# Pool-mixer phase re-ordered by an explicit step plan, with the first FFN's last sum of squares kept in its own tile and a shorter rstd computation

A Trainium2 kernel in Tile, reviewed for correctness before it was run.

## The reference

~~~python
import jax, jax.numpy as jnp
from jax import lax
import numpy as np
D_MODEL = 1024
BATCH = 1
SEQ = 512
DEPTH = 2
DEC_BATCH = 8
DEC_SEQ = 1
PAST_LEN = 2048
PAGE_SIZE = 128
N_A_LAYERS = DEPTH // 2
N_B_LAYERS = DEPTH - N_A_LAYERS
POOL_WINDOWS = (2, 4, 8, 16)
N_POOL_GROUPS = len(POOL_WINDOWS)
POOL_GROUP = D_MODEL // N_POOL_GROUPS
POOL_BUF = max(POOL_WINDOWS) - 1
HEAD_DIM = 64
N_HEADS = D_MODEL // HEAD_DIM
N_KV_HEADS = 4
GROUP = N_HEADS // N_KV_HEADS
KV_DIM = N_KV_HEADS * HEAD_DIM
WINDOW = 128
BLOCK = WINDOW
ROT_DIM = HEAD_DIM // 4
ROPE_THETA = 500000.0
D_FF = 2816
EPS = 1e-5
kernel_name = 'yoco_pool_swa_sink_macaron_step'
def _rmsnorm(x, g):
    xf = x.astype(jnp.float32)
    y = xf * lax.rsqrt(jnp.mean(xf * xf, axis=-1, keepdims=True) + EPS)
    return (y * g.astype(jnp.float32)).astype(x.dtype)
def _swiglu(x, wg, wu, wd):
    return (jax.nn.silu(x @ wg) * (x @ wu)) @ wd
def _rope(x, pos):
    half = ROT_DIM // 2
    inv = jnp.power(ROPE_THETA, -jnp.arange(half, dtype=jnp.float32) * (2.0 / ROT_DIM))
    ang = pos.astype(jnp.float32)[:, None] * inv[None, :]
    shp = (1, ang.shape[0]) + (1,) * (x.ndim - 3) + (half,)
    cos = jnp.cos(ang).reshape(shp)
    sin = jnp.sin(ang).reshape(shp)
    xf = x.astype(jnp.float32)
    x1 = xf[..., :half]
    x2 = xf[..., half:ROT_DIM]
    out = jnp.concatenate([x1 * cos - x2 * sin, x2 * cos + x1 * sin, xf[..., ROT_DIM:]], axis=-1)
    return out.astype(x.dtype)
def _pool_mixer(u, buf, pos0, w_pool, scale):
    B, T, D = u.shape
    ext_raw = jnp.concatenate([buf.astype(u.dtype), u], axis=1)
    ext = ext_raw.astype(jnp.float32)
    cs = jnp.concatenate([jnp.zeros((B, 1, D), jnp.float32), jnp.cumsum(ext, axis=1)], axis=1)
    end = cs[:, POOL_BUF + 1:POOL_BUF + 1 + T]
    pos = pos0 + jnp.arange(T)
    means = []
    for gi, w in enumerate(POOL_WINDOWS):
        c0, c1 = gi * POOL_GROUP, (gi + 1) * POOL_GROUP
        start = cs[:, POOL_BUF + 1 - w:POOL_BUF + 1 - w + T, c0:c1]
        cnt = jnp.minimum(w, pos + 1).astype(jnp.float32)[None, :, None]
        means.append((end[..., c0:c1] - start) / cnt)
    pooled = jnp.concatenate(means, axis=-1)
    diff = (pooled - u.astype(jnp.float32)).reshape(B, T, N_POOL_GROUPS, POOL_GROUP)
    mixed = jnp.einsum('btgc,gcd->btgd', diff, w_pool.astype(jnp.float32)).reshape(B, T, D)
    out = (mixed * scale.astype(jnp.float32)).astype(u.dtype)
    return out, ext_raw[:, -POOL_BUF:]
def _sink_attention(q, k, v, mask, sinks):
    s = jnp.einsum('bnqkgd,bnskd->bnkgqs', q.astype(jnp.float32), k.astype(jnp.float32)) * (HEAD_DIM ** -0.5)
    s = jnp.where(mask[None, :, None, None], s, -jnp.inf)
    sink = sinks.astype(jnp.float32).reshape(1, 1, N_KV_HEADS, GROUP, 1, 1)
    m = jnp.maximum(jnp.max(s, axis=-1, keepdims=True), sink)
    p = jnp.exp(s - m)
    denom = jnp.sum(p, axis=-1, keepdims=True) + jnp.exp(sink - m)
    return jnp.einsum('bnkgqs,bnskd->bnqkgd', p / denom, v.astype(jnp.float32))
def _window_attention(q, kk, vv, wb, pos0, sinks):
    B, T = q.shape[0], q.shape[1]
    qpos = pos0 + jnp.arange(T)
    kpos = pos0 - wb + jnp.arange(wb + T)
    if T % BLOCK == 0 and wb == BLOCK:
        nb = T // BLOCK
        qb = q.reshape(B, nb, BLOCK, N_KV_HEADS, GROUP, HEAD_DIM)
        kb = jnp.concatenate([kk[:, :T].reshape(B, nb, BLOCK, N_KV_HEADS, HEAD_DIM),
                              kk[:, wb:].reshape(B, nb, BLOCK, N_KV_HEADS, HEAD_DIM)], axis=2)
        vb = jnp.concatenate([vv[:, :T].reshape(B, nb, BLOCK, N_KV_HEADS, HEAD_DIM),
                              vv[:, wb:].reshape(B, nb, BLOCK, N_KV_HEADS, HEAD_DIM)], axis=2)
        qp = qpos.reshape(nb, BLOCK)
        kp = jnp.concatenate([kpos[:T].reshape(nb, BLOCK), kpos[wb:].reshape(nb, BLOCK)], axis=1)
    else:
        qb, kb, vb = q[:, None], kk[:, None], vv[:, None]
        qp, kp = qpos[None], kpos[None]
    d = qp[:, :, None] - kp[:, None, :]
    mask = (d >= 0) & (d < WINDOW) & (kp[:, None, :] >= 0)
    o = _sink_attention(qb, kb, vb, mask, sinks)
    return o.reshape(B, T, N_HEADS * HEAD_DIM).astype(q.dtype)
def _trunk(x, pos0, pool_bufs, k_buf, v_buf, norm_g, ffn_w_gate, ffn_w_up, ffn_w_down, pool_w,
           pool_scale, kv_norm_g, w_kv, w_q, w_o, attn_sinks, final_norm_g):
    B, T, _ = x.shape
    pos = pos0 + jnp.arange(T)
    wb = k_buf.shape[1]
    new_pool = []
    kk = vv = None
    for l in range(DEPTH):
        if l == N_A_LAYERS:
            kv = _rmsnorm(x, kv_norm_g) @ w_kv
            k_new = _rope(kv[..., :KV_DIM].reshape(B, T, N_KV_HEADS, HEAD_DIM), pos)
            v_new = kv[..., KV_DIM:].reshape(B, T, N_KV_HEADS, HEAD_DIM)
            kk = jnp.concatenate([k_buf.astype(k_new.dtype), k_new], axis=1)
            vv = jnp.concatenate([v_buf.astype(v_new.dtype), v_new], axis=1)
        x = x + 0.5 * _swiglu(_rmsnorm(x, norm_g[l, 0]), ffn_w_gate[l, 0], ffn_w_up[l, 0], ffn_w_down[l, 0])
        h = _rmsnorm(x, norm_g[l, 1])
        if l < N_A_LAYERS:
            out, nbuf = _pool_mixer(h, pool_bufs[l], pos0, pool_w[l], pool_scale[l])
            new_pool.append(nbuf)
        else:
            j = l - N_A_LAYERS
            q = _rope((h @ w_q[j]).reshape(B, T, N_KV_HEADS, GROUP, HEAD_DIM), pos)
            out = _window_attention(q, kk, vv, wb, pos0, attn_sinks[j]) @ w_o[j]
        x = x + out
        x = x + 0.5 * _swiglu(_rmsnorm(x, norm_g[l, 2]), ffn_w_gate[l, 1], ffn_w_up[l, 1], ffn_w_down[l, 1])
    y = _rmsnorm(x, final_norm_g)
    return y, jnp.stack(new_pool, axis=0), kk[:, -wb:], vv[:, -wb:]
def setup_inputs(seed: int = 0) -> dict:
    key = jax.random.key(seed)
    ks = jax.random.split(key, 20)
    f32 = jnp.float32
    wb = min(WINDOW, PAST_LEN)
    nrm = lambda k, s, sc: jax.random.normal(k, s, f32) * sc
    return {
        'x_prompt': nrm(ks[0], (BATCH, SEQ, D_MODEL), 1.0),
        'x_sample': nrm(ks[1], (DEC_BATCH, DEC_SEQ, D_MODEL), 1.0),
        'state_pool': nrm(ks[2], (N_A_LAYERS, DEC_BATCH, POOL_BUF, D_MODEL), 1.0),
        'cache_k_win': nrm(ks[3], (DEC_BATCH, wb, N_KV_HEADS, HEAD_DIM), 1.0),
        'cache_v_win': nrm(ks[4], (DEC_BATCH, wb, N_KV_HEADS, HEAD_DIM), 1.0),
        'norm_g': 1.0 + nrm(ks[5], (DEPTH, 3, D_MODEL), 0.05),
        'ffn_w_gate': nrm(ks[6], (DEPTH, 2, D_MODEL, D_FF), D_MODEL ** -0.5),
        'ffn_w_up': nrm(ks[7], (DEPTH, 2, D_MODEL, D_FF), D_MODEL ** -0.5),
        'ffn_w_down': nrm(ks[8], (DEPTH, 2, D_FF, D_MODEL), D_FF ** -0.5),
        'pool_w': nrm(ks[9], (N_A_LAYERS, N_POOL_GROUPS, POOL_GROUP, POOL_GROUP), POOL_GROUP ** -0.5),
        'pool_scale': 1.0 + nrm(ks[10], (N_A_LAYERS, D_MODEL), 0.1),
        'kv_norm_g': 1.0 + nrm(ks[11], (D_MODEL,), 0.05),
        'w_kv': nrm(ks[12], (D_MODEL, 2 * KV_DIM), D_MODEL ** -0.5),
        'w_q': nrm(ks[13], (N_B_LAYERS, D_MODEL, N_HEADS * HEAD_DIM), D_MODEL ** -0.5),
        'w_o': nrm(ks[14], (N_B_LAYERS, N_HEADS * HEAD_DIM, D_MODEL), (N_HEADS * HEAD_DIM) ** -0.5),
        'attn_sinks': nrm(ks[15], (N_B_LAYERS, N_HEADS), 0.5),
        'final_norm_g': 1.0 + nrm(ks[16], (D_MODEL,), 0.05),
    }
def reference(x_prompt, x_sample, state_pool, cache_k_win, cache_v_win, norm_g, ffn_w_gate, ffn_w_up,
              ffn_w_down, pool_w, pool_scale, kv_norm_g, w_kv, w_q, w_o, attn_sinks, final_norm_g):
    Bp = x_prompt.shape[0]
    pool0 = jnp.zeros((N_A_LAYERS, Bp, POOL_BUF, D_MODEL), x_prompt.dtype)
    kbuf0 = jnp.zeros((Bp, WINDOW, N_KV_HEADS, HEAD_DIM), x_prompt.dtype)
    y_prompt, pool_prompt, k_win_prompt, v_win_prompt = _trunk(
        x_prompt, 0, pool0, kbuf0, kbuf0, norm_g, ffn_w_gate, ffn_w_up, ffn_w_down, pool_w,
        pool_scale, kv_norm_g, w_kv, w_q, w_o, attn_sinks, final_norm_g)
    y_sample, pool_sample, k_win_sample, v_win_sample = _trunk(
        x_sample, PAST_LEN, state_pool, cache_k_win, cache_v_win, norm_g, ffn_w_gate, ffn_w_up,
        ffn_w_down, pool_w, pool_scale, kv_norm_g, w_kv, w_q, w_o, attn_sinks, final_norm_g)
    return (y_prompt, y_sample, pool_prompt, pool_sample, k_win_prompt, v_win_prompt, k_win_sample, v_win_sample)
_drawn_inputs = setup_inputs
def setup_inputs(seed=0):
    import zlib
    import numpy as np
    out = dict(_drawn_inputs(seed))
    spreads = {}
    factors = {'attn_sinks': 8.0}
    for name, (base, spread) in spreads.items():
        noise = np.random.default_rng([zlib.crc32(name.encode()), seed]).standard_normal(out[name].shape)
        drawn = base * np.exp(spread * noise) if base else spread * noise
        out[name] = __import__('jax').numpy.asarray(drawn.astype(out[name].dtype))
    for name, factor in factors.items():
        out[name] = (out[name] * factor).astype(out[name].dtype)
    return out
~~~

## The kernel before

This version passed the check below.

Parts that the change does not touch are left out, as marked.

~~~python
import math
from contextlib import ExitStack
import numpy as np
import concourse.bass as bass
import concourse.tile as tile
from concourse import mybir
from concourse.masks import make_identity
from concourse._compat import with_exitstack
F32 = mybir.dt.float32
F32R = mybir.dt.float32r
I32 = mybir.dt.int32
AF = mybir.ActivationFunctionType
ALU = mybir.AluOpType
AX = mybir.AxisListType
P = 128
D = 1024
KT = 8
FF = 2816
SP = 512
NS = 8
TOK = SP + NS
TW = TOK + NS
H = TOK // 2
PARTS = (8, 8, 6)
NH = 3
FIRST = 264
NPL = (4, 3, 2, 3)
HD = 64
NB = SP // P
WINS = (2, 4, 8, 16)
EPS = 1e-5
PAST = 2048
NEG = -1.0e30
C_MASK = 0
C_COS = C_MASK + 512
C_SIN = C_COS + TOK
C_SEL = C_SIN + TOK
C_AB = C_SEL + 32
C_CG = C_AB + 2
C_SG = C_CG + TOK
C_END = C_SG + TOK
B_G = 0
B_S = 512
B_T = 520
B_W = 776
PLAN = """
S0 L0 q11 z1 X0 C0 S1 S2 q12 X1 X2 e5 T0 C1 q13 e6 t0 T1 S3 z2 C2 X3 V0 t1 q14 z3 v0 S4 X4
C3 T2 V1 C4 t2 q15 v1 e7 S5 X5 S6 T3 V2 11 r1 t3 X6 T4 t4 V3 v2 C5 v3 10 C6 S7 T5 z4 X7 T6
V4 t5 C7 t6 V5 v4 S8 S9 X8 X9 v5 T7 C8 z5 S10 C9 h0 X10 h1 t7 z6 V6 z7 v6 T8 V7 12 13 v7 t8
S11 h2 X11 C10 T9 C11 h3 S12 V8 20 T10 X12 t9 v8 t10 V9 v9 S13 30 X13 T11 V10 40 C12 S14 h4
41 v10 s3 s1 s4 t11 s0 X14 C13 s2 T12 V11 o0 v11 S15 C14 T13 t12 h5 X15 t13 s5 V12 v12 o1
C15 T14 o2 V13 o3 t14 v13 h6 T15 t15 o4 V14 o5 v14 V15 v15 s6 h7 s7 o6 o7
"""
ON_ACT = (0, 2, 1, 0, 2, 0, 2, 1, 0, 0, 0, 2, 1, 1, 0, 1)
def shape_constants():
# ... lines 56 to 60 left out
    c[:, C_MASK + 256 : C_MASK + 512] = np.where(ok, 0.0, NEG)
    pos = np.concatenate([np.arange(SP), np.full(NS, PAST)]).astype(np.float32)
    inv = np.power(500000.0, -np.arange(8) * (2.0 / 16)).astype(np.float32)
    ang = (inv[:, None] * pos[None, :]).astype(np.float32).astype(np.float64)
# ... lines 65 to 71 left out
    for h in range(0, P, 16):
# ... lines 73 to 75 left out
        c[h + 8 : h + 16, C_SG : C_SG + TOK] = sin
    for gi, w in enumerate(WINS):
        for b in range(NS):
            for r in range(15 - (w - 1), 15):
                c[b * 15 + r, C_SEL + gi * NS + b] = 1.0
    c[:, C_AB] = 1.0
    c[120:, C_AB] = 0.0
    c[120:, C_AB + 1] = 1.0
    band = np.zeros((P, 4, B_W), np.float32)
    t = np.arange(P)[:, None]
    u = np.arange(256)[None, :]
    for gi, w in enumerate(WINS):
        win = (u >= t) & (u < t + w)
        band[:, gi, B_G + 128 : B_G + 384] = np.where(win, 1.0 / w, 0.0) - (u == t)
        cnt = np.minimum(w, u + 1).astype(np.float32)
        band[:, gi, B_T : B_T + 256] = np.where(win, 1.0 / cnt, 0.0) - (u == t)
        for b in range(NS):
            band[112 + b, gi, B_S + b] = 1.0 / w - 1.0
            band[120 + b, gi, B_S + b] = 1.0 / w
    return c, band
def rows(raw):
    return raw.rearrange("p k c -> p (k c)").rearrange("p (r k c) -> p r k c", r=2, k=KT)
class Weights:
    def __init__(self, nc, rawp, splp, chunks_ahead, ahead):
        self.nc, self.rawp, self.splp = nc, rawp, splp
        self.ca, self.ahead = chunks_ahead, ahead
        self.chunks, self.items = [], []
        self.nl = self.na = self.ns = self.ng = 0
        self.late = None
        self.stop = 10**9
        self.pin = lambda ins: ins
    def chunk(self, *dmas):
        self.chunks.append([list(dmas), None, None])
# ... lines 109 to 111 left out
    def home(self, ch, view, dst):
        self.items.append([ch, view, dst])
    def last(self):
        if self.late is not None:
            self.piece(*self.late)
# ... lines 117 to 121 left out
    def begin(self, n):
        c = self.chunks[self.nl]
        if c[1] is None:
            c[1] = self.rawp.tile([P, KT, 256], F32, tag="raw", name=f"raw{self.nl}")
# ... lines 126 to 134 left out
    def sums(self, ch, again):
# ... lines 136 to 138 left out
        def loaded(raw):
            s1 = self.splp.tile([P, 4, P], F32, tag="S", name="S", bufs=4)
# ... lines 141 to 144 left out
        self.chunks[ch][2] = loaded
        def s2(raw):
            V.tensor_tensor(blk(raw, 1, 1), blk(raw, 1, 1), tmp[1], op=ALU.add)
            return blk(raw, 1, 1)
        def s4(raw):
            V.tensor_tensor(blk(raw, 1, 2), blk(raw, 1, 2), blk(raw, 1, 1), op=ALU.add)
            return blk(raw, 1, 2)
# ... lines 152 to 159 left out
    def _split(self, i):
        nc = self.nc
        while self.ns <= min(i, len(self.items) - 1):
# ... lines 163 to 170 left out
            else:
                wh = self.splp.tile([P, 4, P], F32R, tag="wh", name="wh")
                wl = self.splp.tile([P, 4, P], F32R, tag="wl", name="wl")
# ... lines 174 to 185 left out
    def get(self):
# ... lines 187 to 189 left out
        return w
    def prefetch(self):
        self._split(min(self.ng - 1 + self.ahead, self.stop))
@with_exitstack
def yoco_step(ctx, tc, ins, outs):
# ... lines 195 to 198 left out
    V, S, T = nc.vector, nc.scalar, nc.tensor
    cp = ctx.enter_context(tc.tile_pool(name="cp", bufs=1))
    big = ctx.enter_context(tc.tile_pool(name="big", bufs=8))
    rawp = ctx.enter_context(tc.tile_pool(name="rawp", bufs=3))
    splp = ctx.enter_context(tc.tile_pool(name="splp", bufs=6))
    psp = ctx.enter_context(tc.tile_pool(name="psp", bufs=4, space=bass.MemoryType.PSUM))
    cnt = [0]
    def duo():
        cnt[0] += 1
        return psp.tile([P, 2, 512], F32, tag="ps", name=f"ps{cnt[0]}")
    def ps():
        return duo()[:, 0, :]
    def pair(tags, shape, dtype=F32R):
        return tuple(big.tile(shape, dtype, tag=t, name=t) for t in tags)
    XX, TT, HH = ("xh", "xl"), ("th", "tl"), ("hh", "hl")
# ... lines 214 to 216 left out
    def seq(ins):
        return later(ins) if ordered[0] else ins
    def split(dst, src, scale=None):
        hi, lo = dst
        if scale is None:
# ... lines 222 to 227 left out
    def seq(ins):
        return later(ins) if ordered[0] else ins
    def split(dst, src, scale=None):
        hi, lo = dst
        if scale is None:
# ... lines 233 to 239 left out
    W = Weights(nc, rawp, splp, 2, 5)
# ... lines 241 to 318 left out
    for g in range(2):
        for c in range(2):
            half = lambda raw: raw.rearrange("p k c -> p (k c)").rearrange("p (k c) -> p k c", k=4)
            ch = W.chunk(
                *[
                    ld(
                        lambda raw, e=e: half(raw)[e * 64 : (e + 1) * 64],
                        wo5[e, :, g, :, c * 512 : (c + 1) * 512],
                    )
# ... lines 328 to 330 left out
            for m in range(4):
                W.piece(ch, lambda raw, m=m: half(raw)[:, :, m * P : (m + 1) * P])
    plan_ffn(1, 1)
    ident = cp.tile([P, P], F32, name="ident")
    make_identity(nc, ident)
    ones = cp.tile([P, P], F32, name="ones")
    V.memset(ones, 1.0)
    eps = cp.tile([P, 1], F32, name="eps")
    nc.gpsimd.memset(eps, EPS)
    acc = cp.tile([P, TW], F32, name="acc")
    V.memset(acc[:, TOK:], 0.0)
    x = [cp.tile([P, TOK], F32, name=f"x{k}") for k in range(KT)]
    gT = cp.tile([P, 72], F32, name="gT")
    def gcol(n, k):
        return gT[:, n * 8 + k : n * 8 + k + 1]
    N_KV, N_FIN, N_PS = 6, 7, 8
    r_tok = cp.tile([P, 8], F32, name="r_tok")
    R = cp.tile([P, TOK], F32, name="R")
# ... lines 349 to 352 left out
    def square(k, pool, tag, order=lambda ins: ins):
        sq = pool.tile([P, TOK], F32, tag=tag, name="sq", bufs=1 if tag == "rp0" else 2)
        order(S.activation(sq, x[k], AF.Square))
        if k == 0:
            order(V.tensor_copy(acc[:, :TOK], sq))
        else:
            order(V.tensor_tensor(acc[:, :TOK], acc[:, :TOK], sq, op=ALU.add))
    pss_ = [None]
    nsb = [4]
    def rstd_tok(tiles=(0, P, 2 * P, 3 * P, 400)):
        pss_[0] = duo()
        pss = pss_[0][:, 0, :]
        nt = len(tiles)
        for t, lo in enumerate(tiles):
            seq(T.matmul(pss[:, t : t + 1], acc[:, lo : lo + P], ones[:, 0:1], start=True, stop=True))
        v, y, t_ = (cp.tile([P, 7], F32, tag=n, name=n)[:, :nt] for n in ("nv", "ny", "nt"))
        later(V.tensor_scalar(v, pss[:, :nt], 1.0 / D, EPS, op0=ALU.mult, op1=ALU.add))
        seq(V.tensor_scalar(y.bitcast(I32), v.bitcast(I32), 1, None, op0=ALU.arith_shift_right))
        seq(V.tensor_scalar(y.bitcast(I32), y.bitcast(I32), -1.0, float(0x5F3759DF), op0=ALU.mult, op1=ALU.add))
        for it in range(3):
            seq(V.tensor_tensor(t_, y, y, op=ALU.mult))
            seq(V.scalar_tensor_tensor(t_, t_, -0.5, v, op0=ALU.mult, op1=ALU.mult))
            o = r_tok[:, :nt] if it == 2 else y
            seq(V.scalar_tensor_tensor(o, t_, 1.5, y, op0=ALU.add, op1=ALU.mult))
    def rstd_samples():
        pr2 = pss_[0][:, 0, 8 : 8 + NS]
        seq(T.matmul(pr2, r_tok[:, 4:5].broadcast_to([P, P]), ident[:, 112:120], start=True, stop=True))
        seq(S.copy(R[:, SP:], pr2))
    def rstd_all():
        pr, pr2 = pss_[0][:, 1, :], pss_[0][:, 0, 8 : 8 + NS]
        for t in range(4):
            T.matmul(
                pr[:, t * P : (t + 1) * P], r_tok[:, t : t + 1].broadcast_to([P, P]), ident, start=True, stop=True
            )
        T.matmul(pr2, r_tok[:, 4:5].broadcast_to([P, P]), ident[:, 112:120], start=True, stop=True)
        S.copy(R[:, :SP], pr)
        S.copy(R[:, SP:], pr2)
    def terms(w, xx):
        return ((w[0], xx[0]), (w[0], xx[1]), (w[1], xx[0]))
    def mm(w, kk, mov, banks, first, last, halves=(0, 1), pin=seq):
        for i, (a, b) in enumerate(terms(w, mov)):
            for hf in halves:
                ins = T.matmul(
                    banks[:, hf, :H],
                    a[:, kk, :],
                    hcols(b, hf),
                    start=(first and i == 0),
                    stop=(last and i == 2),
                )
                pin(ins)
    def mm_tile(mov, banks, prefetch=True):
        nk = len(mov)
        n = (nk + 1) // 2
        for k0, k1 in ((0, n), (n, nk)):
            w = W.get()
            if prefetch:
                W.prefetch()
            for k in range(k0, k1):
                mm(w, k - k0, mov[k], banks, k == 0, k == nk - 1)
    def product(mov, bank, more=False):
        w = W.get()
        W.prefetch()
        for kk in range(4):
            for i, (a, b) in enumerate(terms(w, mov[kk])):
                T.matmul(
                    bank[:, :H],
                    a[:, kk, :],
                    b,
                    start=(not more and kk == 0 and i == 0),
                    stop=(kk == 3 and i == 2),
                    skip_group_check=more,
                )
    def hidden(g, hs):
        hp = pair(hs.tags, [P, TOK])
        split(hp, g)
        hs.append(hp)
    class Hidden(list):
        def __init__(self, tags):
            self.tags = tags
    copied, there = [], [False]
    def known():
        there[0] = True
        while copied:
            copied.pop(0)()
    def plain_tile(tmp, mov, hs, hooks):
        pg, pu = duo(), duo()
# ... lines 439 to 447 left out
    def plain_end(tmp, pg, pu, hs):
        g = tmp.tile([P, TOK], F32, tag="g", name="g")
        t = tmp.tile([P, TOK], F32, tag="t", name="t")
# ... lines 451 to 468 left out
    def strassen_tile(tmp, xx, tt, hs):
        B = lambda src, ks, hf: [tuple(hcols(z, hf) for z in src[k]) for k in ks]
        lo, up = range(4), range(4, 8)
        g = tmp.tile([P, TOK], F32, tag="g", name="g")
        t = tmp.tile([P, TOK], F32, tag="t", name="t")
        sa = tmp.tile([P, TOK], F32, tag="sa", name="sa")
        sb = tmp.tile([P, H], F32, tag="sb", name="sb", bufs=nsb[0])
# ... lines 476 to 496 left out
    def sums(tmp, n, tt):
        for k in range(4):
            xa = tmp.tile([P, TOK], F32, tag="sa", name="xa")
            xb = tmp.tile([P, TOK], F32, tag="sa", name="xb")
            for kk, xn in ((k, xa), (k + 4, xb)):
                S.activation(xn, x[kk], AF.Copy, scale=gcol(n, kk))
            t12 = tmp.tile([P, TOK], F32, tag="sb", name="t12", bufs=nsb[0])
            t34 = tmp.tile([P, TOK], F32, tag="sb", name="t34", bufs=nsb[0])
# ... lines 505 to 512 left out
            V.scalar_tensor_tensor(t4, t2, -1.0, b21, op0=ALU.mult, op1=ALU.subtract)
            tt[k + 4] = pair(TT, [P, TOK])
            split(tt[k + 4], t34)
            yield
    def ffn(fi, tmp, mov, hooks, tt, tags, after, before_last=None, first=None, by_parts=None, hold=False):
        j = 0
        for pi, n in enumerate(PARTS):
            last = pi == len(PARTS) - 1
            hs = Hidden(tags)
            for _ in range(n):
                if j == 0 and first is not None:
                    plain_end(tmp, *first, hs)
                elif j < NPL[fi]:
                    plain_tile(tmp, mov, hs, hooks)
                else:
                    while hooks:
                        hooks.pop(0)()
                    strassen_tile(tmp, mov, tt, hs)
                j += 1
                W.pin = lambda ins: ins
            nk = (n + 1) // 2
            rest = NH if last and by_parts is not None else 0
            def add(m, bank, hfs):
                c = slice(hfs[0] * H, (hfs[-1] + 1) * H)
                u = tmp.tile([P, TOK], F32, tag="sb", name="u", bufs=nsb[0])[:, c]
                parts = lambda z: z.rearrange("p (h c) -> p h c", c=H)
                pin = later if last and hold and m == KT - 1 else seq
                pin(V.tensor_tensor(parts(u), bank[:, hfs[0] : hfs[-1] + 1, :H], parts(R[:, c]), op=ALU.mult))
                pin(V.scalar_tensor_tensor(x[m][:, c], u, -0.5, x[m][:, c], op0=ALU.mult, op1=ALU.add))
            if last and hold:
                W.stop = W.ng + 2 * KT - 1
            banks = {m: duo() for m in (0, 1)}
            late = []
            for m in (0, 1):
                for k0, k1 in ((0, nk), (nk, n)):
                    w = W.get()
                    for k in range(k0, min(k1, n - 1)):
                        mm(w, k - k0, hs[k], banks[m], k == 0, False)
                    finish()
                late.append((w, m))
            for w, m in late:
                mm(w, n - 1 - nk, hs[n - 1], banks[m], False, True)
            W.prefetch()
            for m in range(KT - rest):
                if m > 1:
                    banks[m] = duo()
                    mm_tile(hs, banks[m])
                add(m, banks[m], (0, 1))
                if last:
                    if hold and m == KT - 1:
                        after(m)
                    if before_last is not None:
                        next(before_last, None)
                    if not hold or m < KT - 1:
                        after(m)
            if rest:
                for _ in range(2 * n):
                    W.get()
                by_parts(hs)
    def ff_pool():
        return tc.tile_pool(name="ff", bufs=2)
    def deferred(n, tmp, tag, tags, lst, w=TOK, hold=False):
        def f(k):
            z = pair(tags, [P, w])
            if hold and k == KT - 1:
                square(k, tmp, tag, later)
            split(tuple(a[:, :TOK] for a in z), x[k], gcol(n, k))
            lst.append(z)
            if not hold or k < KT - 1:
                square(k, tmp, tag)
        return f
    def start_hooks(tmp, n, tt, late, norm_tok=rstd_tok):
        steps = sums(tmp, n, tt)
        step = lambda: next(steps, None)
        there[0] = False
        none = lambda: None
        def norm():
            norm_tok()
            step()
        def norm_all():
            rstd_all()
            known()
        return [none] * late + [norm, none, norm_all] + [step] * 7
    mov1 = []
    with ff_pool() as tmp:
        xv = x_prompt[0].rearrange("(b p) c -> p b c", p=P)
        xt = {}
        def load_x(eng, c, b2):
            xt[c, b2] = big.tile([P, 2, 256], F32, tag=TT[b2], name="xt")
            later(eng.dma_start(xt[c, b2], xv[:, 2 * b2 : 2 * b2 + 2, c * 256 : (c + 1) * 256]))
        grow = tmp.tile([48, P], F32, tag="g", name="grow")
        grow2 = tmp.tile([24, P], F32, tag="g", name="grow2")
        later(nc.scalar.dma_start(grow, norm_g.rearrange("l n (k p) -> (l n k) p", p=P)))
        xs = [big.tile([NS, 512], F32, tag=t, name="xs") for t in HH]
# ... lines 607 to 611 left out
        warm = cp.tile([P, 1], F32, name="warm")
        later(S.activation(warm, ones[:, 0:1], AF.Square))
        for b2 in range(2):
            load_x(nc.scalar, 1, b2)
# ... lines 616 to 620 left out
        W.load(2)
        nc.gpsimd.dma_start(grow2[0:8, :], kv_norm_g.rearrange("(k p) -> k p", p=P))
        nc.gpsimd.dma_start(grow2[8:16, :], final_norm_g.rearrange("(k p) -> k p", p=P))
        nc.gpsimd.dma_start(grow2[16:24, :], pool_scale.rearrange("l (k p) -> (l k) p", p=P))
        sinks = cp.tile([P, 64], F32, name="sinks")
        nsinks = cp.tile([P, 64], F32, name="nsinks")
        sink_s = cp.tile([P, 2], F32, name="sink_s")
        sraw = cp.tile([P, 16], F32, name="sraw")
        mov0, tt = [], {}
        pd = duo()
        for i in range(12):
            later(T.matmul(pd[:, 1, :P], ones, ones, start=True, stop=True))
        later(T.transpose(pd[:, 0, :48], grow, ident[:48, :48]))
        later(S.copy(gT[:, :48], pd[:, 0, :48]))
        def x_tile(k):
            pd = duo()
            for b in range(NB):
                src = xt[k // 2, b // 2][:, b % 2, (k % 2) * P : (k % 2 + 1) * P]
                later(T.transpose(pd[:, 0, b * P : (b + 1) * P], src, ident))
            src = xs[k // 4][:, (k % 4) * P : (k % 4 + 1) * P]
            later(T.transpose(pd[:, 1, :NS], src, ident[:NS, :NS]))
# ... lines 642 to 656 left out
        for k in range(KT):
            if k == 3:
                ws = [ws[0], ws[1], W.get(), W.get()]
            for o, banks in enumerate(first):
                mm(ws[k // 4 * 2 + o], k % 4, mov0[k], banks, k == 0, k == KT - 1, pin=later)
                if not o and k + 2 < KT:
                    x_tile(k + 2)
            if k > 4:
                W.prefetch()
        W.pin = lambda ins: ins
        for k in range(KT):
            square(k, tmp, "g")
        pd = duo()
        T.transpose(pd[:, 0, 48:72], grow2, ident[:24, :24])
        S.copy(gT[:, 48:], pd[:, 0, 48:72])
        prep = {}
        sel = cp.tile([P, 34], F32, name="sel")
        sts = cp.tile([P, KT, NS], F32, name="sts")
        def pool_prep():
            wp3 = pool_w[0].rearrange("g (k p) c -> p (g k) c", p=P)
            def raw(shape, src):
                r = splp.tile(shape, F32, tag="S", name="pr", bufs=4)
                nc.scalar.dma_start(r, src)
                return r
            st = [raw([120, 512], state_pool[0, :, :, i * 512 : (i + 1) * 512].rearrange("b r c -> (b r) c")) for i in (0, 1)]
            nc.scalar.dma_start(sel, consts[:, C_SEL : C_SEL + 34])
            pst = ps()
            for k in range(KT):
                T.matmul(
                    pst[:, k * NS : (k + 1) * NS],
                    st[k // 4][:, (k % 4) * P : (k % 4 + 1) * P],
                    sel[:120, (k // 2) * NS : (k // 2 + 1) * NS],
                    start=True,
                    stop=True,
                )
            V.tensor_copy(sts, pst[:, : KT * NS].rearrange("p (k s) -> p k s", k=KT))
# ... lines 693 to 696 left out
            for i in range(4):
                prep["w", i] = pair(TT, [P, 2, 256])
                split(prep["w", i], raws[i])
                raws.append(raw([P, 512], bands[:, i, :512]))
                yield
            for i in range(4):
                G = big.tile([P, B_T], F32R, tag="th", name="G")
                S.activation(G[:, :512], raws[4 + i], AF.Copy)
                prep["G", i] = G
                raws.append(raw([P, B_W - 512], bands[:, i, 512:]))
            yield
            for i in range(4):
                S.activation(prep["G", i][:, 512:], raws[8 + i][:, : B_T - 512], AF.Copy)
                bt = big.tile([P, 2, 256], F32R, tag="tl", name="bt")
                split((bt[:, 0, :], bt[:, 1, :]), raws[8 + i][:, B_T - 512 :])
                prep["T", i] = bt
                if i % 2:
                    yield
        after = deferred(1, tmp, "g", XX, mov1, TW, True)
        ffn(0, tmp, mov0, start_hooks(tmp, 0, tt, 2), tt, HH, after, pool_prep(), first, hold=True)
    with tc.tile_pool(name="pm", bufs=2) as pm:
        for k in range(KT):
            split(tuple(z[:, TOK:TW] for z in mov1[k]), sts[:, k, :])
        tok0 = (0, 128, 256, 384, 400)
        r5 = pm.tile([P, 1], F32, name="r5", bufs=1)
        def zt(gi):
            pd = duo()
            banks = [pd[:, 0, :], pd[:, 1, :], ps()]
            wh, wl = prep["w", gi]
            views = []
            for tau in range(5):
                o = banks[tau // 2][:, (tau % 2) * 256 : (tau % 2) * 256 + 256]
                views.append(o)
                n = 0
                for kk in range(2):
                    xh, xl = mov1[2 * gi + kk]
                    s = slice(tok0[tau], tok0[tau] + P)
                    for a, b in ((xh, wh), (xh, wl), (xl, wh)):
                        T.matmul(o, a[:, s], b[:, kk, :], start=(n == 0), stop=(n == 5))
                        n += 1
            return views
        def zt_evac(views):
            zh = pm.tile([P, 5, 256], F32R, tag="zh", name="zh")
            zl = pm.tile([P, 5, 256], F32R, tag="zl", name="zl")
            for tau in range(5):
                split((zh[:, tau, :], zl[:, tau, :]), views[tau], r_tok[:, tau : tau + 1] if tau < 4 else r5)
            return zh, zl
        def band(gi, zz):
            zh, zl = zz
            Gt, (th, tl) = prep["G", gi], (prep["T", gi][:, 0, :], prep["T", gi][:, 1, :])
            G = lambda c: Gt[:, B_G + c : B_G + c + 256]
            for mi in range(2):
                m = 2 * gi + mi
                c = slice(mi * P, (mi + 1) * P)
                pd = duo()
                po, pso = pd[:, 0, :], pd[:, 1, :]
                pl = [(0, zh, th), (0, zl, th), (0, zh, tl), (1, zh, G(0)), (1, zl, G(0))]
                pr = [(1, zh, G(256)), (1, zl, G(256)), (2, zh, G(128)), (2, zl, G(128)), (3, zh, G(0)), (3, zl, G(0))]
                for half, lst in ((0, pl), (1, pr)):
                    for i, (tau, z, b) in enumerate(lst):
                        T.matmul(
                            po[:, half * 256 : half * 256 + 256],
                            z[:, tau, c],
                            b,
                            start=(i == 0),
                            stop=(i == len(lst) - 1),
                        )
                bs = Gt[:, B_S : B_S + NS]
                T.matmul(pso[:, :NS], zh[:, 4, c], bs, start=True, stop=False)
                T.matmul(pso[:, :NS], zl[:, 4, c], bs, start=False, stop=True)
                V.scalar_tensor_tensor(
                    x[m][:, SP:], pso[:, :NS], gcol(N_PS, m), x[m][:, SP:], op0=ALU.mult, op1=ALU.add
                )
                V.scalar_tensor_tensor(
                    x[m][:, :SP], po, gcol(N_PS, m), x[m][:, :SP], op0=ALU.mult, op1=ALU.add
                )
                z = pair(XX, [P, TOK])
                split(z, x[m], gcol(2, m))
                mov2.append(z)
        mov2 = []
        hx = pm.tile([P, KT, P], F32, name="hx", bufs=1)
        for k in range(KT):
            S.activation(hx[:, k, 0:120], x[k][:, 400:520], AF.Copy, scale=gcol(1, k))
        z0 = zt(0)
        rstd_tok()
        z1 = zt(1)
        V.tensor_scalar(r5, r_tok[:, 4:5], sel[:, 32:33], sel[:, 33:34], op0=ALU.mult, op1=ALU.add)
        e0 = zt_evac(z0)
        z2 = zt(2)
        e1 = zt_evac(z1)
        band(0, e0)
        z3 = zt(3)
        e2 = zt_evac(z2)
        W.stop = 10**9
        W.prefetch()
        W.pin = later
        band(1, e1)
        e3 = zt_evac(z3)
        band(2, e2)
        band(3, e3)
        for m in range(KT):
            square(m, pm, "sq", later)
        for a in range(2):
            pt = ps()
            for k in range(4):
                T.transpose(pt[:120, k * P : (k + 1) * P], hx[:, a * 4 + k, 0:120], ident)
            hrow = splp.tile([120, 512], F32, tag="S", name="hrow", bufs=4)
            S.activation(hrow, pt[:120, :], AF.Copy, scale=r_tok[:120, 4:5])
            cols = slice(a * 512, (a + 1) * 512)
            nc.gpsimd.dma_start(pool_prompt[0, 0, :, cols], hrow[97:112, :])
            nc.gpsimd.dma_start(pool_sample[0, :, 14, cols], hrow[112:120, :])
    movk = []
    with ff_pool() as tmp:
        later(nc.sync.dma_start(pool_sample[0, :, 0:14, :], state_pool[0, :, 1:15, :]))
        for dst, src in ((k_win_s, cache_k), (v_win_s, cache_v)):
            later(
                nc.sync.dma_start(
                    dst[:, 0:127].rearrange("b s g d -> b s (g d)"), src[:, 1:128].rearrange("b s g d -> b s (g d)")
# ... lines 815 to 819 left out
        tt = {}
        ffn(1, tmp, mov2, start_hooks(tmp, 2, tt, 2), tt, HH, deferred(N_KV, tmp, "g", XX, movk))
    kvs = ExitStack()
    kvp = kvs.enter_context(tc.tile_pool(name="kvp", bufs=1))
    kT2 = kvp.tile([P, 2, TOK], F32, tag="kT", name="kT")
    kT = [kT2[:, g, :] for g in range(2)]
    vtok = kvp.tile([P, NB, 256], F32, name="vtok")
    knew = kvp.tile([NS, 256], F32, name="knew")
    vnew = kvp.tile([NS, 256], F32, name="vnew")
    swap = [i + 8 if i < 8 else i - 8 if i < 16 else i for i in range(32)]
    def rope(out, banks, cosr, sinr, pool, tags):
        n = 1 if tags[0] == "rp0" else 2
        raw = pool.tile([P, TOK], F32, tag=tags[0], name="rp0", bufs=n)
        sw = pool.tile([P, TOK], F32, tag=tags[1], name="rp1", bufs=n)
        S.copy(halves(raw), banks[:, :, :H])
        V.tensor_tensor(out, raw, cosr, op=ALU.mult)
        V.stream_shuffle(sw, raw, swap)
# ... lines 837 to 840 left out
    with ff_pool() as tmp:
        s4 = sinks.rearrange("p (g i b e) -> p g i b e", g=2, i=4, b=4)
        sr = sraw.rearrange("p (g e i) -> p g i e", g=2, e=2)
        for b in range(4):
            for g in range(2):
                V.tensor_copy(s4[:, g, :, b, :], sr[:, g])
        V.tensor_scalar(nsinks, sinks, -1.0, None, op0=ALU.mult)
        V.tensor_scalar(sink_s[:, 1:2], sink_s[:, 0:1], -1.0, None, op0=ALU.mult)
        cs = rawp.tile([P, 2, TOK], F32, tag="raw", name="cs")
        nc.scalar.dma_start(cs.rearrange("p a t -> p (a t)"), consts[:, C_COS : C_COS + 2 * TOK])
        def kv_pass(after):
            banks = [duo() for _ in range(2)]
            for k0 in (0, 4):
                ws = [W.get(), W.get()]
                W.prefetch()
                for k in range(k0, k0 + 4):
                    for w, bk in zip(ws, banks):
                        mm(w, k - k0, movk[k], bk, k == 0, k == KT - 1)
                    after(k)
            return banks
        def during_k(k):
            if k == 1:
                rstd_tok()
            if k == 3:
                rstd_all()
        mov3, tt = [], {}
        steps = sums(tmp, 3, tt)
        def during_v(k):
            mov3.append(pair(HH, [P, TOK]))
# ... lines 870 to 878 left out
        vT = [tmp.tile([P, TOK], F32, tag="g", name="vT") for g in range(2)]
        for g in range(2):
            V.tensor_tensor(halves(vT[g]), vb[g][:, :, :H], halves(R), op=ALU.mult)
        def outputs():
            win = tmp.tile([P, 256], F32, tag="t", name="win")
# ... lines 884 to 905 left out
        def attention_prep():
            for i in range(4):
                kc.append(splp.tile([P, 2, 256], F32, tag="S", name="kc", bufs=4))
# ... lines 909 to 932 left out
    with tc.tile_pool(name="at", bufs=2) as at:
        cst = at.tile([P, 512], F32, name="cst", bufs=1)
        nc.scalar.dma_start(cst, consts[:, C_MASK : C_MASK + 512])
        csq = at.tile([P, 2, TOK], F32, name="csq", bufs=1)
        nc.scalar.dma_start(csq.rearrange("p a t -> p (a t)"), consts[:, C_CG : C_CG + 2 * TOK])
        cosq, sinq = csq[:, 0, :], csq[:, 1, :]
        qz = [at.tile([P, 2, 4, NS], F32, name=f"qz{g}", bufs=1) for g in range(2)]
        for g in range(2):
            nc.gpsimd.memset(qz[g], 0.0)
        nr8 = at.tile([P, NB], F32, name="nr8", bufs=1)
        oS = at.tile([P, KT, NS], F32, name="oS", bufs=1)
        oT, qraw = [], {}
        def q_half(banks, k0):
            w = W.get()
            W.prefetch()
# ... lines 948 to 953 left out
        def q_evac(t, banks):
            qraw[t] = big.tile([P, TOK], F32, tag="th", name="qraw")
            later(S.copy(halves(qraw[t]), banks[:, :, :H]))
            if t % 4 == 0:
                turned[t // 4] = at.tile([P, TOK], F32, tag="qT", name="qG", bufs=1)
# ... lines 959 to 961 left out
        def q_turn(s):
            G = turned[s]
            sw = at.tile([P, TOK], F32, tag="rp0", name="rp1", bufs=1)
# ... lines 965 to 981 left out
        class Unit:
# ... lines 983 to 999 left out
            def softmax(self):
                c0 = self.t * 8 + self.h * 4
                nm, self.den = (at.tile([P, 4], F32, tag=n, name=n) for n in ("nm", "den"))
                pool = at if (2 * self.t + self.h) % 3 < 2 else kvp
                sm = pool.tile([P, 2, TOK], F32, tag="sm" if pool is at else "kT", name="sm")
# ... lines 1005 to 1025 left out
                for i in range(4):
# ... lines 1027 to 1031 left out
                    )
            def scale(self):
                den = self.den
                seq(V.reciprocal(den, den))
# ... lines 1036 to 1086 left out
            def values_out(self):
                po = self.po
                po3 = po.rearrange("p (b e q) -> p b e q", b=2, e=2)
                if self.h == 0:
                    oT.append(big.tile([P, SP], F32, tag="th", name="oT"))
# ... lines 1092 to 1102 left out
        for t in range(4):
            q_part(t, 0)
            if t == 1:
                seq(V.tensor_scalar(nr8, r_tok[:, :NB], -0.125, None, op0=ALU.mult))
                rstd_samples()
                rs8 = at.tile([P, NS], F32, name="rs8", bufs=1)
# ... lines 1109 to 1119 left out
        prT = at.tile([P, P], F32, name="prT", bufs=1)
        sT = at.tile([P, P], F32, name="sT", bufs=1)
# ... lines 1122 to 1136 left out
        def sample_softmax():
            pd = ps()
            seq(T.transpose(pd[:, :P], sT, ident))
            smx = at.tile([P, 4], F32, name="smx", bufs=1)
            pr = at.tile([P, P], F32, name="pr", bufs=1)
# ... lines 1142 to 1148 left out
            return pr
        def sample_turn(pr):
            pk = ps()
            seq(T.transpose(pk[:, :P], pr, ident))
# ... lines 1153 to 1187 left out
        def load_values():
            vc.append(rawp.tile([P, NS, 256], F32, tag="raw", name="vc"))
# ... lines 1190 to 1221 left out
    with ff_pool() as tmp:
        tt = {}
        yt = [tmp.tile([P, 4, 512], F32, name="yt", bufs=1)]
        ys = []
        xgs, waiting = {}, []
        A, L = slice(FIRST, FIRST + P), slice(FIRST + P, TOK)
        toks = (slice(0, P), slice(P, 2 * P), A, L)
        E = slice(FIRST - P, FIRST)
# ... lines 1230 to 1233 left out
        def turn(k):
# ... lines 1235 to 1240 left out
            def out(one, other):
                if k == 4 and len(yt) < 2:
                    yt.append(rawp.tile([P, 4, 512], F32, tag="raw", name="yt1"))
                if k % 4 == 0:
                    ys.append(big.tile([P, 512], F32, tag=XX[k // 4], name="ys"))
# ... lines 1246 to 1252 left out
        def scaled(k, c):
            if k not in xgs:
                xgs[k] = tmp.tile([P, TOK], F32, tag=("t", "sa")[k % 2], name="xg")
            seq(S.activation(xgs[k][:, c], x[k][:, c], AF.Copy, scale=gcol(N_FIN, k)))
        def final_after(k):
# ... lines 1258 to 1262 left out
            W.ahead += 2
            if len(waiting) > 2:
                k = waiting.pop(0)
                turn(k)(*engines[k % 2])
        rh = tmp.tile([P, 2], F32, name="rh", bufs=1)
        gB = big.tile([P, NH * P], F32, tag="hh", name="gB")
# ... lines 1269 to 1271 left out
        nv, ny, nt, rr = (tmp.tile([P, 8], F32, name=n, bufs=1) for n in ("fv", "fy", "ft", "fr"))
        g_fin = final_norm_g.rearrange("(o c) -> o c", o=1)[:, (KT - NH) * P :].broadcast_to([P, NH * P])
        def newton(c, *between):
# ... lines 1275 to 1282 left out
            seq(V.scalar_tensor_tensor(rr[:, c], t_, 1.5, y, op0=ALU.add, op1=ALU.mult))
        def scale(y, r, on_act):
            r = rr[:, r : r + 1]
            if on_act:
# ... lines 1287 to 1295 left out
        def tail(hs):
# ... lines 1297 to 1300 left out
            for i, tk in enumerate((A, L)):
# ... lines 1302 to 1304 left out
                old.append(big.tile([P, NH * P], F32, tag=XX[i], name="old"))
# ... lines 1306 to 1319 left out
            def add(j, bank):
                m = KT - NH + j
                u = tmp.tile([P, TOK], F32, tag="sb", name="u", bufs=nsb[0])[:, c]
                seq(V.tensor_tensor(u, bank, R[:, c], op=ALU.mult))
                seq(V.scalar_tensor_tensor(x[m][:, c], u, -0.5, x[m][:, c], op0=ALU.mult, op1=ALU.add))
                sq = tmp.tile([P, TOK], F32, tag="g", name="sq")
# ... lines 1326 to 1328 left out
            def finished(i, bank):
                z = big.tile([P, NH * P], F32, tag="hl", name="z")
                seq(V.scalar_tensor_tensor(z, bank, rh[:, i : i + 1], old[i], op0=ALU.mult, op1=ALU.add))
                sq = tmp.tile([P, TOK], F32, tag="g", name="sq")[:, : NH * P]
# ... lines 1333 to 1343 left out
            p5 = products(0)
            out3 = turn(waiting.pop(0))
            plus5 = add(0, p5)
            out3(S.copy, V.tensor_copy)
            plus5()
            p6 = products(1)
            out4 = turn(waiting.pop(0))
            so_far = square_sums(out4.bank, (A, L))
            plus6 = add(1, p6)
# ... lines 1353 to 1397 left out
_INS = ['x_prompt', 'x_sample', 'state_pool', 'cache_k_win', 'cache_v_win', 'norm_g', 'ffn_w_gate', 'ffn_w_up',
        'ffn_w_down', 'pool_w', 'pool_scale', 'kv_norm_g', 'w_kv', 'w_q', 'w_o', 'attn_sinks', 'final_norm_g']
_OUTS = [((1, 512, 1024), 'float32'), ((8, 1, 1024), 'float32'), ((1, 1, 15, 1024), 'float32'),
         ((1, 8, 15, 1024), 'float32'), ((1, 128, 4, 64), 'float32'), ((1, 128, 4, 64), 'float32'),
         ((8, 128, 4, 64), 'float32'), ((8, 128, 4, 64), 'float32')]
def kernel(**inputs):
# ... lines 1404 to 1411 left out
    for name, a in given.items():
        arrays[f"in_{name}_dram"] = a
        args.append(nc.dram_tensor(f"in_{name}_dram", a.shape, mybir.dt.from_np(a.dtype), kind="ExternalInput").ap())
    outs = []
    for i, (shape, dtype) in enumerate(_OUTS):
        dt = mybir.dt.from_np(np.dtype(dtype))
        outs.append(nc.dram_tensor(f"out_{i}_dram", shape, dt, kind="ExternalOutput").ap())
# ... lines 1419 to 1423 left out
~~~

## The change

The phase between the first and second FFN is cut into small steps: projections, evacuations, bands, residual adds, splits, squares, history rows and weight prefetches. `MPLAN` issues them in a chosen order, and the instructions that go through `seq` or `later` are pinned to that order. The fifth-token-tile projections of all four groups share one two-bank PSUM tile, so the other slots can rotate faster. To shorten the wait for the norm, the square of the last x tile goes into a separate `held` tile that is reduced by its own matmuls. The rstd for this norm comes from a ScalarE square root, a reciprocal and one Newton step, with the activation tables warmed beforehand and restored afterwards.

~~~diff
--- before.py
+++ after.py
@@ -42,8 +42,13 @@
 B_G = 0
 B_S = 512
 B_T = 520
 B_W = 776
+MPLAN = """
+h2 h0 Z0 h4 h5 Y0 n0 e0 h6 Z1 Y1 h3 e2 h1 Z2 e4 Y2 e9 e5 e1 e3 B0 h7 x0 e7 e6 s0 e8 B1 x1 e14
+s1 q0 e12 e11 w1 B2 Z3 Y3 x2 e10 w2 w3 s2 B3 e17 x3 s3 e13 e18 w4 B4 e16 q1 e19 u0 q2 q3 x4 t0
+B5 s4 e15 B6 x5 x6 s5 B7 q4 q5 s6 x7 w5 s7 q6 t1 q7
+"""
 PLAN = """
 S0 L0 q11 z1 X0 C0 S1 S2 q12 X1 X2 e5 T0 C1 q13 e6 t0 T1 S3 z2 C2 X3 V0 t1 q14 z3 v0 S4 X4
 C3 T2 V1 C4 t2 q15 v1 e7 S5 X5 S6 T3 V2 11 r1 t3 X6 T4 t4 V3 v2 C5 v3 10 C6 S7 T5 z4 X7 T6
 V4 t5 C7 t6 V5 v4 S8 S9 X8 X9 v5 T7 C8 z5 S10 C9 h0 X10 h1 t7 z6 V6 z7 v6 T8 V7 12 13 v7 t8
@@ -358,22 +363,31 @@
         else:
             order(V.tensor_tensor(acc[:, :TOK], acc[:, :TOK], sq, op=ALU.add))
     pss_ = [None]
     nsb = [4]
-    def rstd_tok(tiles=(0, P, 2 * P, 3 * P, 400)):
+    def rstd_tok(tiles=(0, P, 2 * P, 3 * P, 400), last=None):
         pss_[0] = duo()
         pss = pss_[0][:, 0, :]
         nt = len(tiles)
-        for t, lo in enumerate(tiles):
-            seq(T.matmul(pss[:, t : t + 1], acc[:, lo : lo + P], ones[:, 0:1], start=True, stop=True))
+        parts = [acc] if last is None else [acc, last]
+        for i, z in enumerate(parts):
+            for t, lo in enumerate(tiles):
+                o = pss[:, i * 8 + t : i * 8 + t + 1]
+                seq(T.matmul(o, z[:, lo : lo + P], ones[:, 0:1], start=True, stop=True))
         v, y, t_ = (cp.tile([P, 7], F32, tag=n, name=n)[:, :nt] for n in ("nv", "ny", "nt"))
         later(V.tensor_scalar(v, pss[:, :nt], 1.0 / D, EPS, op0=ALU.mult, op1=ALU.add))
-        seq(V.tensor_scalar(y.bitcast(I32), v.bitcast(I32), 1, None, op0=ALU.arith_shift_right))
-        seq(V.tensor_scalar(y.bitcast(I32), y.bitcast(I32), -1.0, float(0x5F3759DF), op0=ALU.mult, op1=ALU.add))
-        for it in range(3):
+        if last is not None:
+            later(V.scalar_tensor_tensor(v, pss[:, 8 : 8 + nt], 1.0 / D, v, op0=ALU.mult, op1=ALU.add))
+            later(S.activation(y, v, AF.Sqrt))
+            later(V.reciprocal(y, y))
+        else:
+            seq(V.tensor_scalar(y.bitcast(I32), v.bitcast(I32), 1, None, op0=ALU.arith_shift_right))
+            seq(V.tensor_scalar(y.bitcast(I32), y.bitcast(I32), -1.0, float(0x5F3759DF), op0=ALU.mult, op1=ALU.add))
+        steps = 3 if last is None else 1
+        for it in range(steps):
             seq(V.tensor_tensor(t_, y, y, op=ALU.mult))
             seq(V.scalar_tensor_tensor(t_, t_, -0.5, v, op0=ALU.mult, op1=ALU.mult))
-            o = r_tok[:, :nt] if it == 2 else y
+            o = r_tok[:, :nt] if it == steps - 1 else y
             seq(V.scalar_tensor_tensor(o, t_, 1.5, y, op0=ALU.add, op1=ALU.mult))
     def rstd_samples():
         pr2 = pss_[0][:, 0, 8 : 8 + NS]
         seq(T.matmul(pr2, r_tok[:, 4:5].broadcast_to([P, P]), ident[:, 112:120], start=True, stop=True))
@@ -570,13 +584,18 @@
                     W.get()
                 by_parts(hs)
     def ff_pool():
         return tc.tile_pool(name="ff", bufs=2)
+    held = []
     def deferred(n, tmp, tag, tags, lst, w=TOK, hold=False):
         def f(k):
             z = pair(tags, [P, w])
+            if hold and k == 3:
+                later(S.activation(warm, ones[:, 0:1], AF.Sqrt))
             if hold and k == KT - 1:
-                square(k, tmp, tag, later)
+                held.append(big.tile([P, TW], F32, tag="hh", name="held"))
+                nc.gpsimd.memset(held[0][:, TOK:], 0.0)
+                later(S.activation(held[0][:, :TOK], x[k], AF.Square))
             split(tuple(a[:, :TOK] for a in z), x[k], gcol(n, k))
             lst.append(z)
             if not hold or k < KT - 1:
                 square(k, tmp, tag)
@@ -718,94 +737,97 @@
         for k in range(KT):
             split(tuple(z[:, TOK:TW] for z in mov1[k]), sts[:, k, :])
         tok0 = (0, 128, 256, 384, 400)
         r5 = pm.tile([P, 1], F32, name="r5", bufs=1)
-        def zt(gi):
-            pd = duo()
-            banks = [pd[:, 0, :], pd[:, 1, :], ps()]
+        fifth, zviews = [], {}
+        def zt(gi, taus):
+            if gi not in zviews:
+                pd = duo()
+                zviews[gi] = [pd[:, tau // 2, tau % 2 * 256 : tau % 2 * 256 + 256] for tau in range(4)]
+            if 4 in taus:
+                if not fifth:
+                    fifth.append(duo())
+                zviews[gi].append(fifth[0][:, gi % 2, gi // 2 * 256 : gi // 2 * 256 + 256])
             wh, wl = prep["w", gi]
-            views = []
-            for tau in range(5):
-                o = banks[tau // 2][:, (tau % 2) * 256 : (tau % 2) * 256 + 256]
-                views.append(o)
+            for tau in taus:
                 n = 0
                 for kk in range(2):
                     xh, xl = mov1[2 * gi + kk]
                     s = slice(tok0[tau], tok0[tau] + P)
                     for a, b in ((xh, wh), (xh, wl), (xl, wh)):
-                        T.matmul(o, a[:, s], b[:, kk, :], start=(n == 0), stop=(n == 5))
+                        seq(T.matmul(zviews[gi][tau], a[:, s], b[:, kk, :], start=(n == 0), stop=(n == 5)))
                         n += 1
-            return views
-        def zt_evac(views):
-            zh = pm.tile([P, 5, 256], F32R, tag="zh", name="zh")
-            zl = pm.tile([P, 5, 256], F32R, tag="zl", name="zl")
-            for tau in range(5):
-                split((zh[:, tau, :], zl[:, tau, :]), views[tau], r_tok[:, tau : tau + 1] if tau < 4 else r5)
-            return zh, zl
-        def band(gi, zz):
-            zh, zl = zz
+        zs = {}
+        def zt_evac(gi, tau):
+            if gi not in zs:
+                zs[gi] = tuple(pm.tile([P, 5, 256], F32R, tag=n, name=n) for n in ("zh", "zl"))
+            r = r_tok[:, tau : tau + 1] if tau < 4 else r5
+            split(tuple(z[:, tau, :] for z in zs[gi]), zviews[gi][tau], r)
+        bands_ = {}
+        def band(m):
+            gi, mi = m // 2, m % 2
+            zh, zl = zs[gi]
             Gt, (th, tl) = prep["G", gi], (prep["T", gi][:, 0, :], prep["T", gi][:, 1, :])
             G = lambda c: Gt[:, B_G + c : B_G + c + 256]
-            for mi in range(2):
-                m = 2 * gi + mi
-                c = slice(mi * P, (mi + 1) * P)
-                pd = duo()
-                po, pso = pd[:, 0, :], pd[:, 1, :]
-                pl = [(0, zh, th), (0, zl, th), (0, zh, tl), (1, zh, G(0)), (1, zl, G(0))]
-                pr = [(1, zh, G(256)), (1, zl, G(256)), (2, zh, G(128)), (2, zl, G(128)), (3, zh, G(0)), (3, zl, G(0))]
-                for half, lst in ((0, pl), (1, pr)):
-                    for i, (tau, z, b) in enumerate(lst):
-                        T.matmul(
-                            po[:, half * 256 : half * 256 + 256],
-                            z[:, tau, c],
-                            b,
-                            start=(i == 0),
-                            stop=(i == len(lst) - 1),
-                        )
-                bs = Gt[:, B_S : B_S + NS]
-                T.matmul(pso[:, :NS], zh[:, 4, c], bs, start=True, stop=False)
-                T.matmul(pso[:, :NS], zl[:, 4, c], bs, start=False, stop=True)
-                V.scalar_tensor_tensor(
-                    x[m][:, SP:], pso[:, :NS], gcol(N_PS, m), x[m][:, SP:], op0=ALU.mult, op1=ALU.add
-                )
-                V.scalar_tensor_tensor(
-                    x[m][:, :SP], po, gcol(N_PS, m), x[m][:, :SP], op0=ALU.mult, op1=ALU.add
-                )
-                z = pair(XX, [P, TOK])
-                split(z, x[m], gcol(2, m))
-                mov2.append(z)
+            c = slice(mi * P, (mi + 1) * P)
+            pd = duo()
+            bands_[m] = po, pso = pd[:, 0, :], pd[:, 1, :]
+            pl = [(0, zh, th), (0, zl, th), (0, zh, tl), (1, zh, G(0)), (1, zl, G(0))]
+            pr = [(1, zh, G(256)), (1, zl, G(256)), (2, zh, G(128)), (2, zl, G(128)), (3, zh, G(0)), (3, zl, G(0))]
+            for half, lst in ((0, pl), (1, pr)):
+                for i, (tau, z, b) in enumerate(lst):
+                    o = po[:, half * 256 : half * 256 + 256]
+                    seq(T.matmul(o, z[:, tau, c], b, start=(i == 0), stop=(i == len(lst) - 1)))
+            bs = Gt[:, B_S : B_S + NS]
+            seq(T.matmul(pso[:, :NS], zh[:, 4, c], bs, start=True, stop=False))
+            seq(T.matmul(pso[:, :NS], zl[:, 4, c], bs, start=False, stop=True))
+        def band_evac(m):
+            po, pso = bands_.pop(m)
+            for c, p_ in ((slice(SP, TOK), pso[:, :NS]), (slice(0, SP), po)):
+                seq(V.scalar_tensor_tensor(x[m][:, c], p_, gcol(N_PS, m), x[m][:, c], op0=ALU.mult, op1=ALU.add))
+        def band_split(m):
+            z = pair(XX, [P, TOK])
+            split(z, x[m], gcol(2, m))
+            mov2.append(z)
         mov2 = []
         hx = pm.tile([P, KT, P], F32, name="hx", bufs=1)
-        for k in range(KT):
-            S.activation(hx[:, k, 0:120], x[k][:, 400:520], AF.Copy, scale=gcol(1, k))
-        z0 = zt(0)
-        rstd_tok()
-        z1 = zt(1)
-        V.tensor_scalar(r5, r_tok[:, 4:5], sel[:, 32:33], sel[:, 33:34], op0=ALU.mult, op1=ALU.add)
-        e0 = zt_evac(z0)
-        z2 = zt(2)
-        e1 = zt_evac(z1)
-        band(0, e0)
-        z3 = zt(3)
-        e2 = zt_evac(z2)
-        W.stop = 10**9
-        W.prefetch()
-        W.pin = later
-        band(1, e1)
-        e3 = zt_evac(z3)
-        band(2, e2)
-        band(3, e3)
-        for m in range(KT):
-            square(m, pm, "sq", later)
-        for a in range(2):
+        def hx_copy(k):
+            seq(S.activation(hx[:, k, 0:120], x[k][:, 400:520], AF.Copy, scale=gcol(1, k)))
+        def norm():
+            rstd_tok(last=held[0])
+            seq(V.tensor_scalar(r5, r_tok[:, 4:5], sel[:, 32:33], sel[:, 33:34], op0=ALU.mult, op1=ALU.add))
+        def hx_turn(a):
             pt = ps()
             for k in range(4):
-                T.transpose(pt[:120, k * P : (k + 1) * P], hx[:, a * 4 + k, 0:120], ident)
+                seq(T.transpose(pt[:120, k * P : (k + 1) * P], hx[:, a * 4 + k, 0:120], ident))
             hrow = splp.tile([120, 512], F32, tag="S", name="hrow", bufs=4)
-            S.activation(hrow, pt[:120, :], AF.Copy, scale=r_tok[:120, 4:5])
+            seq(S.activation(hrow, pt[:120, :], AF.Copy, scale=r_tok[:120, 4:5]))
             cols = slice(a * 512, (a + 1) * 512)
             nc.gpsimd.dma_start(pool_prompt[0, 0, :, cols], hrow[97:112, :])
             nc.gpsimd.dma_start(pool_sample[0, :, 14, cols], hrow[112:120, :])
+        def prefetch(i):
+            W.stop = W.ng - 1 + i
+            W.prefetch()
+        W.pin = later
+        ordered[0] = True
+        steps = {
+            "Z": lambda n: zt(n, range(4)),
+            "Y": lambda n: zt(n, (4,)),
+            "n": lambda n: norm(),
+            "h": hx_copy,
+            "e": lambda n: zt_evac(n // 5, n % 5),
+            "B": band,
+            "x": band_evac,
+            "s": band_split,
+            "q": lambda n: square(n, pm, "sq", later),
+            "t": hx_turn,
+            "w": prefetch,
+            "u": lambda n: later(S.activation(warm, ones[:, 0:1], AF.Silu)),
+        }
+        for step in MPLAN.split():
+            steps[step[0]](int(step[1:]))
+        ordered[0] = False
+        W.stop = 10**9
     movk = []
     with ff_pool() as tmp:
         later(nc.sync.dma_start(pool_sample[0, :, 0:14, :], state_pool[0, :, 1:15, :]))
         for dst, src in ((k_win_s, cache_k), (v_win_s, cache_v)):
~~~

## The check

The check is the build for the chip, then a run in the instruction-level simulator with its race detector on. The run must end, and the outputs must be finite and agree with the reference within bounds. The ways it can end:

A. it passes
B. a data race: two accesses to the same memory (SBUF, PSUM or DRAM) that nothing orders, a PSUM bank conflict among them
C. a semaphore race: a wait that different increments can meet, or an increment or clear that is not ordered with a wait and can change what the wait sees
D. deadlock or hang: instructions wait on each other for ever, whether the build finds the cycle, the simulator stops, or the run times out
E. NaN or inf turns up in an output or on the way
F. wrong values: finite, but they differ from the reference by more than the check allows
G. a read of memory that was never written or still holds another tile's data, or an access out of bounds
H. the build refuses the kernel: no space, an operand or instruction that the hardware rules do not allow, or a check of the builder such as low-precision accumulation
I. the chip stops the program with an error

## The review, before the run

The main risk is a pinned program order that contradicts either the data or the slots. Dependencies follow trace order, so each step must stand after its producers, and no new tile may wait for a release that comes later in the plan.

**Plan completeness.** The plan holds h0–h7, Z0–Z3, Y0–Y3, e0–e19, B0–B7, x0–x7, s0–s7, q0–q7, t0, t1, w1–w5, n0 and u0, each once. `mov2.append(z)` needs the s steps ascending, and they are. `square` needs q0 first, because it copies into `acc`. q0 comes after n0, which reads the old `acc`.

**Producers.**
- Every e follows its Z or Y, and also n0, which writes `r_tok` and `r5`.
- B0 follows e0–e4, B2 follows e5–e9, B4 follows e10–e14 (e13 is the last), and B6 follows e15–e19 (e15 stands directly before it).
- Each x follows its B, and each s and q follows its x.
- All eight `hx_copy` steps precede x0, so the history rows see the old x.

**PSUM, 4 slots of two banks.**
- Z0, the shared `fifth`, `pss` and Z1 fill all four.
- Z2 takes the slot of `pss`, whose readers are in n0.
- B0 takes Z0's slot after e0–e3. Before B1, x0 and e5–e8 have freed two more.
- The last peaks are Z3 (`fifth`, Z2, B2, Z3) and B3 (`fifth`, Z2, Z3, B3), four each. B3 relies on x2, which precedes it.
- e19 frees `fifth` before t0. B6 has at most B5, `pt` and itself. No tile waits on a later step.

**`fifth`.** Groups 0 and 2 share bank 0, and groups 1 and 3 share bank 1, in separate halves. Y2 follows e4 and Y3 follows e9. Each group of six matmuls closes before the next starts, so a `start` clears no open sum. Tile orders same-bank accesses within a tensor.

**SBUF slots.**
- `zh`/`zl` have two buffers. Group 2 first writes at e14, after B0 and B1; group 3 at e17, after B2 and B3.
- XX is full with `mov1`. s0 and s1 come after Z0/Y0, s2 and s3 after Z1/Y1, s4 and s5 after Z2/Y2, s6 and s7 after Z3/Y3.
- In `hh`, the last part has six hidden tiles, so `held` makes seven of eight.
- w1–w5 split five items in total, the reach of the former single prefetch with `ahead` 5, within six `wh`/`wl` slots. The old `W.stop` ended one item before the last item taken.

**`held`.** GpSimd zeroes columns 520–527 and ScalarE writes 0–519. The last matmul slice is 400–527, so every byte read was written. The tile lives in `big`, which outlasts the FFN pool.

**Numerics.** `acc` holds the squares of k = 0–6 and `held` holds k = 7. The sums land in columns 0–4 and 8–12 of `pss`. `v` is the first over D plus EPS, plus the second over D; EPS enters once. Then y = 1/sqrt(v), and the step y(1.5 − 0.5·v·y²) goes to `r_tok`, since `it == steps - 1` at once. The Trainium skill's "ScalarE: Activation LUTs" page measures sqrt at up to 58 ULP over [1,2), and a Newton step removes an error of that size. Callers without `last` keep three steps.

**Names.** `warm` is assigned before the closure runs. The outer `steps` is rebound before the KV phase uses it. `ordered[0]` is reset to False and `W.stop` to 10**9.

**Least trust: SBUF space.** `held` is TW wide, so the `hh` slots grow from 2080 to 2112 bytes, 256 bytes per partition in all. From the visible tiles, the mixer phase comes to about 210.1 KB. The KV phase, with `kvp` and three `sb` buffers, comes to about 210.3 KB, and the attention phase to about 212.8 KB. The Trainium skill's SBUF page gives about 208 KiB usable (212,992 bytes). It fits on what is shown, but parts of those phases are left out. `AF.Silu` in step u restores the FFN's table set; the gate code is not visible, but a plan tuned around that warm-up suggests the function is already in use.

Chances: A 83%, B 3%, C 1%, D 4%, E 1%, F 3%, G 1%, H 4%, I 0%.

Forecast: A.

## The result

The version passed the check. It also gave the right result on a Trainium2 chip.

## Which parts matter

Each of these was run through the same check:

- the change without its part at lines 577 to 578 (from `if hold and k == KT - 1:`) of the kernel before: was refused by the build ("IndexError: list index out of range /   line 1438, in kernel: yoco_step(tc, args, outs) /   line 823, in yoco_step: steps[step[0]](int(step[1:]))")

## Why

The plan works because every step stands after what it reads, and every new tile can get a slot from steps already traced. Dependencies follow trace order, so the position in `MPLAN` decides which version of a buffer a step sees.

**`held`.** `rstd_tok(last=held[0])` reads `z[:, lo : lo + P]`, and the last slice is 400–527. ScalarE writes columns 0–519, and `nc.gpsimd.memset(held[0][:, TOK:], 0.0)` writes 520–527. Without the memset, that slice would be a read of memory that was never written. `r5` would not hide a NaN in rows 120–127 of that sum, since NaN times the zero in `sel[:, 32:33]` is still NaN. With zeros those rows stay finite, and `r5` becomes 1 there, as the history sums need (variant not run).

The one run with a part left out puts back the old square for the last tile. Nothing is then appended to `held`, and the build stops with "IndexError: list index out of range" under the `MPLAN` dispatch. `held[0]` is the list index in `norm` that fits. This shows that the append and its reader belong together; it does not test the arithmetic.

**Two sums in one bank.** The partial sums go to columns 0–4 and 8–12 of `pss`, each by one matmul with `start=True, stop=True`, and VectorE adds them. The Trainium skill's page "PSUM — Partial Sum Buffer" says a starting matmul clears the written-bits of the whole bank, in the quadrants it writes, but not its data, so finished columns survive. With this loop order and a start flag on each column's first matmul, accumulating `held` onto the columns of `acc` would fail on the chip: the later starts clear the earlier columns' bits, and the second pass overwrites columns 0–3 instead of adding (not run).

`fifth` must respect the same rule. Groups 0 and 2 share one bank in separate halves, as do groups 1 and 3. Each sum of six matmuls is closed before the next starts, and e4 and e9 read the first halves before Y2 and Y3 write the second.

**PSUM slots.** Four tiles are live more than once, for example at B0 with `fifth`, Z1 and Z2. The last two such moments hold `fifth`, Z2, B2 and Z3, then `fifth`, Z2, Z3 and B3. B3 gets its slot because x2 has already read B2. After e13, e19 and e15 the pressure falls.

**`zh` and `zl`.** Two buffers serve four groups. e14 is the first write of group 2 and stands after B1, the last reader of group 0. Suppose e14 stood just before x0. In code order that gives e14, x0, e8, B1. e14 would wait for B1. B1 would need a PSUM slot while `fifth`, Z1, Z2 and B0 hold all four, and the two that can be freed need x0 or e8. If those are pinned behind e14 on an engine they share, nothing moves (not run; the bodies of `later` and `split` are left out).

**`acc` and `x`.** q0 overwrites `acc` and stands after n0, which reads it. All h steps stand before x0, so the history rows are taken from the old `x`.

**Numerics.** EPS enters once. A Newton step turns a relative error e into about 1.5·e². The 58 ULP quoted in the review is about 7e-6 and becomes about 7e-11, before the step's own fp32 rounding. That figure was measured only on [1,2).

**Not settled.** No run that got past the build varies the plan order, the Newton count, the memset or the table warm-ups. The SBUF margin is not shown either; the build only shows that everything fits.

## On a chip

The version also gave the right result on a Trainium2 chip, by the result printed above, so the ScalarE square root followed by one Newton step was good enough there for the inputs used. Other inputs, and whether the warmed activation tables save time, stay open; nothing shown measures either.

## The review in hindsight

The review forecast A and was right. What decided it was the bookkeeping: producers before consumers for each letter of the plan, the PSUM count at Z3 and B3 ("`fifth`, Z2, Z3, B3"), and the check that group 2's first write at e14 stands after B0 and B1.

The `held` paragraph closed the uninitialised-read question with exact columns, 520–527 against the slice 400–527. It could have followed those rows on to `r5`, where the value must be finite before it is multiplied by zero.

There is one real weakness. The SBUF totals, such as "about 212.8 KB" against about 208 KiB, look precise although parts of those phases are left out, as the review itself says. The build's acceptance settles the question; the sum did not. The review also did not say why, with this loop order and a start flag on each column's first matmul, the two partial sums need separate columns under the bank-wide clearing of written-bits. It only noted that they have them.

## What to carry to other kernels

When a phase is rewritten as an explicit step list, check three things for each step: its producers stand earlier, its old-value readers stand earlier, and any new tile's slot is freed by earlier steps. Count the live PSUM tiles at the fullest points. When a sum is split into parts that share a PSUM bank, look at where each start flag falls, because it clears written-bits over the whole bank in the quadrants it writes, but leaves the data. When a tile is read in slices wider than its payload, check that the padding is written too.
